# A change to a kernel

A Trainium2 kernel in Tile. Each change is traced through the code before it is run; then its result is given, and at the end why.

## The inputs

From the reference program:

~~~python
D_MODEL = 1024
BATCH = 1
SEQ = 256
DEPTH = 1
CHUNK = 64
Q_BLOCK = 2 * CHUNK
HEAD_DIM = 64
CONV_CH = 256
CONV_W = 3
SB_HEADS = 6
FOX_HEADS = 6
SB_DIM = SB_HEADS * HEAD_DIM
FOX_DIM = FOX_HEADS * HEAD_DIM
D_MIX = CONV_CH + SB_DIM + FOX_DIM
D_IN = 3 * CONV_CH + 3 * SB_DIM + 3 * FOX_DIM + FOX_HEADS
N_MOD = 6
N_EXPERTS = 32
TOP_K = 4
D_EXPERT = D_MODEL
SWIGLU_ALPHA = 1.702
SWIGLU_LIMIT = 7.0
EPS = 1e-6
kernel_name = 'hybrid_conv_stickbreak_fox_moe_adaln'
_drawn_inputs = setup_inputs
def setup_inputs(seed: int = 0) -> dict:
    key = jax.random.key(seed)
    ks = jax.random.split(key, 24)
    nrm = jax.random.normal
    f32 = jnp.float32
    L, D, E = DEPTH, D_MODEL, N_EXPERTS
    return {
        'x': nrm(ks[0], (BATCH, SEQ, D), f32),
        'c': nrm(ks[1], (BATCH, D), f32),
        'norm1_g': 1.0 + 0.05 * nrm(ks[2], (L, D), f32),
        'w_ada': 0.5 * D ** -0.5 * nrm(ks[3], (L, D, N_MOD * D), f32),
        'b_ada': 0.02 * nrm(ks[4], (L, N_MOD * D), f32),
        'w_in': D ** -0.5 * nrm(ks[5], (L, D, D_IN), f32),
        'conv_w': CONV_W ** -0.5 * nrm(ks[6], (L, CONV_W, CONV_CH), f32),
        'sb_q_g': 1.0 + 0.05 * nrm(ks[7], (L, HEAD_DIM), f32),
        'sb_k_g': 1.0 + 0.05 * nrm(ks[8], (L, HEAD_DIM), f32),
        'fox_q_g': 1.0 + 0.05 * nrm(ks[9], (L, HEAD_DIM), f32),
        'fox_k_g': 1.0 + 0.05 * nrm(ks[10], (L, HEAD_DIM), f32),
        'fox_f_b': 2.0 + 0.5 * nrm(ks[11], (L, FOX_HEADS), f32),
        'out_norm_g': 1.0 + 0.05 * nrm(ks[12], (L, D_MIX), f32),
        'w_out': D_MIX ** -0.5 * nrm(ks[13], (L, D_MIX, D), f32),
        'norm2_g': 1.0 + 0.05 * nrm(ks[14], (L, D), f32),
        'router_w': D ** -0.5 * nrm(ks[15], (L, D, E), f32),
        'router_b': 0.01 * nrm(ks[16], (L, E), f32),
        'w_mlp1': D ** -0.5 * nrm(ks[17], (L, E, D, 2 * D_EXPERT), f32),
        'b_mlp1': 0.01 * nrm(ks[18], (L, E, 2 * D_EXPERT), f32),
        'w_mlp2': D_EXPERT ** -0.5 * nrm(ks[19], (L, E, D_EXPERT, D), f32),
        'b_mlp2': 0.01 * nrm(ks[20], (L, E, D), f32),
    }
def setup_inputs(seed=0):
    import zlib
    import numpy as np
    out = dict(_drawn_inputs(seed))
    spreads = {}
    factors = {'sb_q_g': 5.896,
     'sb_k_g': 6.644,
     'fox_q_g': 6.262,
     'fox_k_g': 5.046,
     'router_b': 3.484,
     'b_mlp1': 28.214,
     'b_mlp2': 34.867}
    for name, (base, spread) in spreads.items():
        noise = np.random.default_rng([zlib.crc32(name.encode()), seed]).standard_normal(out[name].shape)
        drawn = base * np.exp(spread * noise) if base else spread * noise
        out[name] = __import__('jax').numpy.asarray(drawn.astype(out[name].dtype))
    for name, factor in factors.items():
        out[name] = (out[name] * factor).astype(out[name].dtype)
    return out
~~~

## The kernel

This version passes the check below. Parts that the changes do not touch are left out, as marked.

~~~python
from contextlib import ExitStack
import concourse.bass as bass
import concourse.tile as tile
from concourse import mybir
from concourse.masks import make_identity
from concourse._compat import with_exitstack
F32 = mybir.dt.float32
F32R = mybir.dt.float32r
BF16 = mybir.dt.bfloat16
I32 = mybir.dt.int32
U32 = mybir.dt.uint32
AF = mybir.ActivationFunctionType
# ... lines 13 to 15 left out
P = 128
D = 1024
KD = D // P
S = 256
NT = S // P
NE = 32
TOPK = 4
HD = 64
# ... lines 24 to 64 stand in the diff
        return psB.tile([P, 512], F32, tag="J", name=name)
    def pb(name):
        return psB.tile([P, 512], F32, tag="B", name=name)
    def mm(out, lhsT, rhs, start, stop):
        nc.tensor.matmul(out, lhsT, rhs, start=start, stop=stop, skip_group_check=True)
    def mm3(out, lhsT, rhs, start, stop):
# ... lines 71 to 81 stand in the diff
    def view(pair, pattern, **kw):
        return tuple(t.rearrange(pattern, **kw) for t in pair)
    nc.scalar.preload_act_table_set("natural_log_exp_and_others")
    p1 = const.tile([P, NP1], F32, name="p1")
# ... lines 86 to 93 stand in the diff
    for i in range(3):
        r = slice(i * NE, (i + 1) * NE)
# ... lines 96 to 102 stand in the diff
    NFX = masks[:, 10:13, :]
    nc.vector.memset(nones, -1.0)
    nc.vector.memset(zero, 0.0)
    def keep(out, src, fill, sign, op):
        nc.gpsimd.affine_select(out=out, in_=src, compare_op=op, fill=fill, base=0,
                                pattern=[[-sign, P]], channel_multiplier=sign)
    LE = const.tile([P, P], F32, name="LE")
    keep(LE, ones, 0.0, -1, ALU.is_ge)
# ... lines 111 to 113 left out
    keep(ONGT[:, 1, :], ones, 0.0, 1, ALU.is_gt)
    GT = ONGT[:, 1, :]
    for t, sign, op in ((NSB, -1, ALU.is_gt), (NFX, 1, ALU.is_ge)):
        nc.vector.memset(t[:, 1, :], 0.0)
        for b in (0, 2):
            keep(t[:, b, :], zero, BIG, sign, op)
# ... lines 120 to 126 stand in the diff
    SELE = const.tile([P, NE], F32, name="SELE")
    for j in range(4):
        r = slice(32 * j, 32 * j + 32)
        nc.vector.tensor_copy(SELE[r, :], ident[r, r])
    SEL6 = SELE[:, 0:6]
    slots = const.tile([P, S], F32, name="slots")
# ... lines 133 to 139 stand in the diff
    nc.vector.memset(epsc, EPS)
# ... lines 141 to 265 stand in the diff
        q, k = qk[0][:, 2 * pair, :], qk[0][:, 2 * pair + 1, :]
        ps = pa(f"sb{pair}")
        for blk in range(2):
            for j in range(2):
                r = slice(64 * j, 64 * j + 64)
                if blk == 0:
                    mm(ps[:, j, 0:256], k[r, 0:P], q[r, :], True, False)
# ... lines 273 to 279 stand in the diff
        nc.vector.scalar_tensor_tensor(r, z, 0.0, e, op0=ALU.max, op1=ALU.add)
        for b in (0, 2):
            blk_ = r[:, :, b * P:(b + 1) * P]
            nc.vector.tensor_mul(blk_, blk_, LT.rearrange("p (o s) -> p o s", o=1).to_broadcast([P, 2, P]))
        return ps, e, r
    def sb_weights(ps, e, r):
        for j in range(2):
            mm(ps[:, j, 0:384], NGE, r[:, j, :], False, False)
            mm(ps[:, j, P:S], nones, r[:, j, 256:384], False, True)
        for j in range(2):
            nc.vector.tensor_tensor(e[:, j, :], ps[:, j, 0:384], NSB.rearrange("p b s -> p (b s)"), op=ALU.add)
        nc.scalar.activation(e, e, AF.Exp)
        return e
    def values(w, chunk):
        ps = pb(f"pv{chunk}")
        head = 2 * (chunk - 2)
        for t in range(NT):
            for j in range(2):
                o = ps[64 * j:64 * j + 64, 0:256] if t == 0 else ps[64 * j:64 * j + 64, P:S]
                rhs = w[:, j, 0:256] if t == 0 else w[:, j, 256:384]
                mm(o, v[:, t, (head + j) * HD:(head + j + 1) * HD], rhs, t == 0, t == 1)
        sq = t4o(f"hn{chunk}")
        nc.scalar.copy(sq[:, 512:512 + S], ps[:, 0:S])
        nc.scalar.activation(sq[:, 0:S], sq[:, 512:512 + S], AF.Square)
        return sq
    def head_norm(sq, chunk):
        ps = pb(f"hnps{chunk}")
        mm(ps[:, 0:S], BD, sq[:, 0:S], True, True)
        rsqrt_mean(sq[:, 256:256 + S], ps[:, 0:S], HD)
        nc.vector.scalar_tensor_tensor(yT[:, chunk, :], sq[:, 512:512 + S], p1[:, C_ON + chunk:C_ON + chunk + 1],
# ... lines 310 to 320 stand in the diff
        for t in range(NT):
            mm(ps[:, 8 * t:8 * t + 6], part[:, t * P:(t + 1) * P], SEL6, True, True)
        f = sm.tile([P, NT, 6], F32, tag="f", name="f")
        g = sm.tile([P, NT, 6], F32, tag="f", name="g")
        nc.vector.tensor_tensor(f, ps[:, 0:16].rearrange("p (t n) -> p t n", t=NT)[:, :, 0:6],
                                p1[:, C_FB:C_FB + 6].rearrange("p (o n) -> p o n", o=1).to_broadcast([P, NT, 6]),
                                op=ALU.add)
        nc.scalar.activation(g, f, AF.Abs)
        nc.scalar.activation(g, g, AF.Exp, scale=-1.0)
        nc.scalar.activation(g, g, AF.Ln, bias=1.0)
# ... lines 331 to 337 stand in the diff
            for t in range(NT):
                nc.vector.tensor_scalar(fa[:, j, t, :], LE, logf[:, t, 2 * pair + j:2 * pair + j + 1], None, op0=ALU.mult)
        ps = pa(f"fx{pair}")
        for blk in range(2):
            for j in range(2):
                r = slice(64 * j, 64 * j + 64)
# ... lines 344 to 353 left out
        for j in range(2):
# ... lines 355 to 358 left out
            for b, cols in ((0, slice(0, P)), (1, slice(P, 384))):
                nc.scalar.activation(w[:, j, cols], w[:, j, cols], AF.Exp, bias=st[:, j, 0, b:b + 1],
                                     accum_out=st[:, j, 1, b:b + 1])
# ... lines 362 to 365 left out
    def fox_weights(tt, w, pair):
        ps = pa(f"fxT{pair}")
        wT = tt[:, 0:768].rearrange("p (h s) -> p h s", h=2)
        for j in range(2):
            for b in range(3):
                nc.tensor.transpose(ps[:, j, b * P:(b + 1) * P], w[:, j, b * P:(b + 1) * P], ident)
        nc.scalar.copy(wT, ps[:, :, 0:384])
        return wT
    def conv_taps(ps, b):
        tt = t4o(f"cvt{b}")
        nc.scalar.copy(tt[:, 0:S], ps[:, 0:S])
        vp = tt[:, 256:256 + S + 2]
        nc.vector.memset(vp[:, 0:2], 0.0)
        nc.vector.tensor_mul(vp[:, 2:], tt[:, 0:S], ps[:, S:2 * S])
        cw = p1[:, C_CW + 3 * b:C_CW + 3 * b + 3]
        y = sm.tile([P, S], F32, tag="part", name=f"cy{b}")
        nc.vector.tensor_scalar(y, vp[:, 0:S], cw[:, 0:1], None, op0=ALU.mult)
        nc.vector.scalar_tensor_tensor(y, vp[:, 1:S + 1], cw[:, 1:2], y, op0=ALU.mult, op1=ALU.add)
        nc.vector.scalar_tensor_tensor(y, vp[:, 2:S + 2], cw[:, 2:3], y, op0=ALU.mult, op1=ALU.add)
        return y
    def conv_out(ps, y, b):
        sq = t4o(f"hn{b}")
# ... lines 388 to 415 stand in the diff
            ops[t] = pa(f"op{t}")
        ps = ops[t]
        for i, k in enumerate(ks):
            for n in ns:
                mm(ps[:, n, :], yT[:, k, t * P:(t + 1) * P], wo[k // 2][:, k % 2, n * 512:(n + 1) * 512],
                   first and i == 0, last and i == len(ks) - 1)
    be = const.tile([3 * NE, NB], BF16, name="be")
    def biases(i, n):
        cs = slice(2 * D * i, 2 * D * i + n)
        raw = load(be_d[:, cs], f"be{i}", 3 * NE)[:, 0:n]
        nc.scalar.copy(be[:, cs], raw)
# ... lines 427 to 498 stand in the diff
    idf = const.tile([P, NT, 8], F32, name="idf")
    tw = const.tile([P, NT, 8], F32, name="tw")
    rs = const.tile([P, NT, 3], F32, name="rs")
    mask = const.tile([P, NT, NE], F32, name="mask")
    gate = const.tile([P, NT, NE], F32, name="gate")
    ss2 = const.tile([P, NT, 2], F32, name="ss2")
# ... lines 505 to 544 stand in the diff
        for i in range(TOPK):
            one = idf[:, t, i:i + 1]
            if i == 0:
                nc.vector.tensor_scalar(mask[:, t, :], iote, one, None, op0=ALU.is_equal)
            else:
                nc.vector.scalar_tensor_tensor(mask[:, t, :], iote, one, mask[:, t, :], op0=ALU.is_equal, op1=ALU.add)
    def gates(t):
        nc.vector.tensor_scalar(rs[:, t, 0:1], top[:, t, 0:1], -1.0, None, op0=ALU.mult)
        nc.scalar.activation(tw[:, t, 0:TOPK], top[:, t, 0:TOPK], AF.Exp, bias=rs[:, t, 0:1],
                             accum_out=rs[:, t, 1:2])
        nc.vector.reciprocal(rs[:, t, 2:3], rs[:, t, 1:2])
        nc.vector.tensor_scalar(tw[:, t, 0:TOPK], tw[:, t, 0:TOPK], rs[:, t, 2:3], None, op0=ALU.mult)
        for i in range(TOPK):
            one = idf[:, t, i:i + 1]
            w = tw[:, t, i:i + 1]
            if i == 0:
                nc.vector.tensor_scalar(gate[:, t, :], iote, one, w, op0=ALU.is_equal, op1=ALU.mult)
            else:
# ... lines 563 to 582 stand in the diff
    mm(ps[:, NE:2 * NE], ones, mask[:, 0, :], True, False)
    mm(ps[:, NE:2 * NE], LE, mask[:, 1, :], False, True)
    pos = const.tile([P, NT, NE], F32, name="pos")
    nc.vector.tensor_tensor(pos, ps[:, 0:NT * NE].rearrange("p (t n) -> p t n", t=NT), mask, op=ALU.mult)
    ps = pb("cnt")
    for t in range(NT):
        mm(ps[0:1, 0:NE], ones[:, 0:1], mask[:, t, :], t == 0, t == NT - 1)
    cnt = const.tile([1, NE], I32, name="cnt")
    kept = {64: 0, 96: 256, 224: 768}
    kept_o = t4o("kept")
    kept_160 = const.tile([P, KD * 64], F32, name="kept_160")
    w1s, w2s = {}, {}
    todo = [(e, i) for e in range(NE) for i in range(12)]
# ... lines 596 to 603 stand in the diff
        for t in range(NT):
            at = slots[:, base:base + m].rearrange("p (o c) -> p o c", o=1).to_broadcast([P, len(es), m])
            nc.vector.tensor_tensor(oh[:, t], at, bcast(pos[:, t, es[0]:es[0] + len(es)], m), op=ALU.is_equal)
    def gather(xg, oh, w, name):
        ps = pa(f"xg{name}").rearrange("p b m -> p (b m)")
        for k in range(KD):
# ... lines 610 to 620 left out
        ps = pb(f"og{name}")
# ... lines 622 to 627 left out
    def first(e, G, xg, m, name, a=None):
        n = 512 * m // P
        u = pj(f"u{name}")
        jobs = [(ident3[:, e:e + 1].to_broadcast([3 * NE, m]), be[:, G * D:(G + 1) * D])]
        for k in range(KD):
            jobs.append((xg[:, k], w1s[e][4 * G + k // 2][:, k % 2 * D:(k % 2 + 1) * D]))
        for i, (lhsT, w) in enumerate(jobs):
            w, c = inner(w, m)
# ... lines 636 to 642 stand in the diff
        ln = a[:, 0:n]
        nc.vector.tensor_scalar(gl, u[:, 0:n], 7.0, None, op0=ALU.min)
        nc.scalar.activation(sg, gl, AF.Sigmoid, scale=1.702)
        nc.vector.tensor_scalar(ln, u[:, n:2 * n], 7.0, -7.0, op0=ALU.min, op1=ALU.max)
        nc.vector.scalar_tensor_tensor(ln, ln, 1.0, gl, op0=ALU.add, op1=ALU.mult)
        nc.vector.tensor_mul(ln, ln, sg)
        return ln
    def turned(ln, m, aT, name):
        n = 512 * m // P
        ps = pb(f"aT{name}")
        for j in range(n // P):
            nc.tensor.transpose(ps[:, j * P:(j + 1) * P], ln[:, j * P:(j + 1) * P], ident)
        nc.scalar.copy(aT.rearrange("p j s -> p (j s)"), ps[:, 0:n])
    def second(e, aT, m, name):
        n = D * m // P
        ps = pj(f"o{name}")
# ... lines 659 to 677 left out
    def more_first(e, base, m):
# ... lines 679 to 681 left out
        a, xg = ov[:, 128:384], ov[:, 384:384 + KD * m].rearrange("p (k e c) -> p k e c", k=KD, e=1)
# ... lines 683 to 686 left out
    def more_second(e, base, m):
# ... lines 688 to 697 left out
        aT = kept_at(base, m)
# ... lines 699 to 710 left out
            if blocks[1:]:
                if_more(n_e, body, e, blocks[1:])
    ready = {}
# ... lines 714 to 720 stand in the diff
                gates(t)
        onehot(oh, 0, CAP, [e, e + 1])
        for t in range(NT):
            nc.vector.tensor_tensor(og[:, t], oh[:, t], bcast(gate[:, t, e:e + 2], CAP), op=ALU.mult)
        gather(xg, oh, 2 * CAP, e)
# ... lines 726 to 732 stand in the diff
    for e in range(NE):
        if e:
            prefetch(4)
        xg, sc = ready.pop(e)
        aT = [sm.tile([P, 2, P], F32, tag="aT", bufs=4, name=f"aT{e}_{G}") for G in range(2)]
# ... lines 738 to 747 stand in the diff
        turned(a, CAP, aT[1], f"{e}_1")
        ps = second(e, aT, CAP, str(e))
        if e % 2 == 0:
            o = t4o(f"o{e}")
        for h in range(2):
            r = slice(64 * h, 64 * h + 64)
            nc.vector.tensor_mul(o[64 * (e % 2):64 * (e % 2) + 64, 512 * h:512 * h + 512], ps[r, :], g2[r, :])
# ... lines 755 to 759 left out
def _layout(inp):
    import numpy as np
    f = {k: np.asarray(v) for k, v in inp.items()}
    def cols(v, n=P):
        return v.reshape(-1, n).T
    def rows(v, n):
        return np.broadcast_to(v.reshape(1, -1), (P, n))
    def pad(v):
        return np.concatenate([v, np.zeros((P - v.shape[0], v.shape[1]), np.float32)], 0)
    w_in = f["w_in"][0]
    twice = lambda v: np.concatenate([v, v]).reshape(P, 1)
    fw = np.concatenate([w_in[:, 3072:], np.zeros((D, 26), np.float32)], axis=1)
    fw = fw.reshape(KD, P, 32).transpose(1, 0, 2).reshape(P, KD * 32)
    p1 = np.concatenate([
        cols(f["c"][0]), cols(f["norm1_g"][0]), cols(f["norm2_g"][0]), cols(f["out_norm_g"][0]),
# ... lines 775 to 785 stand in the diff
    for m in range(2):
        q0 = 768 + m * 1152
        for pr in range(3):
            pick += [(q0 + 128 * pr, 128), (q0 + 384 + 128 * pr, 128)]
    pick += [(768 + 768, 384), (1920 + 768, 384)]
    pick += [(256, 128), (512, 128), (384, 128), (640, 128), (0, 256)]
    win = np.concatenate([w_in[:, a:a + n] for a, n in pick], axis=1)
# ... lines 793 to 799 stand in the diff
        "w2": f["w_mlp2"][0].reshape(NE, 4, 2, P, D).transpose(0, 1, 3, 2, 4).reshape(NE, 4, P, CH),
    }
def kernel(**inputs):
    import numpy as np
    import concourse.bacc as bacc
    from concourse.bass_utils import run_bass_kernel_spmd
    arrays = {f"in_{k}": np.ascontiguousarray(v) for k, v in _layout(inputs).items()}
    nc = bacc.Bacc("TRN2", target_bir_lowering=False, num_devices=1)
    args = [nc.dram_tensor(k, v.shape, mybir.dt.from_np(v.dtype), kind="ExternalInput").ap() for k, v in arrays.items()]
    args.append(nc.dram_tensor("out", (S, D), F32, kind="ExternalOutput").ap())
# ... lines 810 to 813 left out
~~~

## The check

Each version is built for the chip and then run in the instruction-level simulator with its race detector on. The run must end, and the outputs must be finite and agree with the reference within bounds. A version can fail by a data race, a semaphore race, a deadlock, NaN or inf, wrong values, a read of memory that it has not written, or a refusal by the build. The simulator fills memory that was never written with NaN and refuses most reads of bytes that still belong to an earlier tile. Tile gives a tile its slot at its first write; tiles of one tag take their slots in the order in which the code first writes them, while other ready work may be reordered; a deadlock over slots is found when the kernel is built.

## Change 1, to the kernel above

~~~diff
--- before.py
+++ after.py
@@ -24,41 +24,35 @@
 EPS = 1e-6
 BIG = -1.0e30
 CH = 2048
-SLOTS = 10
-HIGH = 4
-ATT = 2
-RING = SLOTS + HIGH + ATT
+KINDS = {"l": 5, "h": 8, "x": 2, "c": 3}
+RING = "xcclhhhhhhcxhhllll"
 CAP = 64
 MORE = ((64, 32), (96, 64), (160, 64), (224, 32))
 C_C, C_N1, C_N2, C_ON, C_CW, C_G = 0, 8, 16, 24, 32, 38
-C_FB, C_RB, C_BC, C_BA, C_FW = 42, 48, 80, 128, 384
-NP1 = C_FW + KD * 32
+C_FB, C_RB, C_BC = 42, 48, 80
+NP1 = 128
 NB = 3 * D
 def bcast(ap, n):
     return ap.rearrange("p (a o) -> p a o", o=1).to_broadcast([ap.shape[0], ap.shape[1], n])
 @with_exitstack
-def trunk(ctx: ExitStack, tc: tile.TileContext, x_d, p1_d, rw_d, be_d, ada_d, win_d, wout_d, w1_d, w2_d, out_d):
+def trunk(ctx: ExitStack, tc: tile.TileContext, x_d, p1_d, p2_d, be_d, ada_d, win_d, wout_d, w1_d, w2_d, out_d):
     nc = tc.nc
     const = ctx.enter_context(tc.tile_pool(name="const", bufs=1))
-    ring = ctx.enter_context(tc.tile_pool(name="ring", bufs=SLOTS))
-    tmp = ctx.enter_context(tc.tile_pool(name="tmp", bufs=3))
+    ring = ctx.enter_context(tc.tile_pool(name="ring", bufs=2))
+    tmp = ctx.enter_context(tc.tile_pool(name="tmp", bufs=2))
     sm = ctx.enter_context(tc.tile_pool(name="sm", bufs=2))
     psA = ctx.enter_context(tc.tile_pool(name="psA", bufs=2, space=PSUM))
     psB = ctx.enter_context(tc.tile_pool(name="psB", bufs=2, space=PSUM))
-    def big(name):
-        return ring.tile([P, CH], F32, tag="w", name=name)
-    def high(name):
-        return ring.tile([P, CH], F32, tag="h", bufs=HIGH, name=name)
-    def att(name):
-        return ring.tile([P, CH], F32, tag="a", bufs=ATT, name=name)
-    def early(name, dtype=F32):
-        t = big(name)
-        nc.vector.tensor_copy(t[:, 0:1].bitcast(dtype), ones[:, 0:1])
-        return t
+    def big(kind, name):
+        return ring.tile([P, CH], F32, tag=kind, bufs=KINDS[kind], name=name)
     def t4(name):
-        return tmp.tile([P, 1024], F32, tag="t4", name=name)
+        return tmp.tile([P, 1024], F32, tag="t4", bufs=1, name=name)
+    def t2k(name, dtype=F32):
+        return tmp.tile([P, 512], dtype, tag="t2", name=name)
     def t4o(name):
         return tmp.tile([P, 1024], F32, tag="o", name=name)
+    def t1k(name):
+        return sm.tile([P, 256], F32, tag="aT", bufs=4, name=name)
     def pa(name):
         return psA.tile([P, 2, 512], F32, tag="A", name=name)
     def pj(name):
@@ -71,11 +65,11 @@
         for i, j in ((0, 0), (0, 1), (1, 0)):
             mm(out, lhsT[i].bitcast(F32R), rhs[j].bitcast(F32R), start and i + j == 0, stop and i == 1)
     def load(src, name, p=P):
-        t = big(name)[0:p, 0:src.shape[1]]
+        t = big("l", name)[0:p, 0:src.shape[1]]
         nc.sync.dma_start(t, src)
         return t
     def split(t, name):
-        hi, lo = high(f"{name}h"), high(f"{name}l")
+        hi, lo = big("h", f"{name}h"), big("h", f"{name}l")
         nc.scalar.copy(hi.bitcast(F32R), t)
         nc.vector.tensor_tensor(lo.bitcast(F32R), t, hi, op=ALU.subtract)
         return hi, lo
@@ -86,8 +80,9 @@
     nc.scalar.dma_start(p1, p1_d)
     xr = const.tile([P, NT, D], F32, name="xr")
     nc.sync.dma_start(xr, x_d.rearrange("(t p) d -> p t d", p=P))
-    rw = const.tile([P, KD * NE], F32, name="rw")
-    nc.scalar.dma_start(rw, rw_d)
+    fw, ba, rw = (t1k(n) for n in ("fw", "ba", "rw"))
+    for i, t in enumerate((fw, ba, rw)):
+        nc.scalar.dma_start(t, p2_d[i])
     ident = const.tile([P, P], F32, name="ident")
     make_identity(nc, ident)
     ident3 = const.tile([3 * NE, NE], BF16, name="ident3")
@@ -96,7 +91,7 @@
         nc.vector.tensor_copy(ident3[r, :], ident[r, r])
     ones = const.tile([P, P], F32, name="ones")
     nc.vector.memset(ones, 1.0)
-    masks = big("masks").rearrange("p (n c) -> p n c", c=P)
+    masks = big("c", "masks").rearrange("p (n c) -> p n c", c=P)
     nones, LT, NGE, zero, BD = (masks[:, i, :] for i in range(5))
     ONGT = masks[:, 5:7, :]
     NSB = masks[:, 7:10, :]
@@ -120,7 +115,7 @@
     nc.vector.memset(BD, 0.0)
     nc.vector.memset(BD[0:64, 0:64], 1.0)
     nc.vector.memset(BD[64:128, 64:128], 1.0)
-    SEL = const.tile([P, P], F32, name="SEL")
+    SEL = const.tile([P, 1], F32, name="SEL")
     nc.vector.memset(SEL, 0.0)
     for j in range(4):
         nc.vector.memset(SEL[32 * j:32 * j + 1, :], 1.0)
@@ -133,7 +128,7 @@
     iote = const.tile([P, NE], F32, name="iote")
     for t, base in ((slots, 1), (iote, 0)):
         n = t.shape[1]
-        ints = tmp.tile([P, 1024], I32, tag="t4", name=f"iota{base}")[:, 0:n]
+        ints = t2k(f"iota{base}", I32)[:, 0:n]
         nc.gpsimd.iota(ints, pattern=[[1, n]], base=base, channel_multiplier=0)
         nc.vector.tensor_copy(t, ints)
     epsc = const.tile([P, 1], F32, name="epsc")
@@ -141,125 +136,103 @@
     def rsqrt_mean(out, in_, n):
         nc.scalar.activation(out, in_, AF.Ln, scale=1.0 / n, bias=epsc)
         nc.scalar.activation(out, out, AF.Exp, scale=-0.5)
-    hTh = early("hTh", F32R).rearrange("p (k s) -> p k s", k=KD)
-    hTl = early("hTl", F32R).rearrange("p (k s) -> p k s", k=KD)
-    hT2 = (hTh, hTl)
-    qk = [early(n).rearrange("p (i s) -> p i s", s=S) for n in ("qkSB", "qkFX")]
-    v = early("v").rearrange("p (t n) -> p t n", t=NT)
-    yT = early("yT").rearrange("p (k s) -> p k s", k=KD)
+    hT2 = tuple(big("c", f"hT{i}").rearrange("p (k s) -> p k s", k=KD) for i in "hl")
     ada, win, wout = {}, {}, {}
-    order = [(ada, 4 * m + c) for c in range(4) for m in (0, 1)]
-    order.insert(4, (win, 0))
-    rest = [(ada, 8 + c) for c in range(4)] + [(ada, 4 * m + c) for c in range(4) for m in (3, 4)]
-    rest += [(ada, 20 + c) for c in range(4)]
-    order.append((win, 6))
-    for c in (1, 7, 2, 3, 8, 4, 5, 9, 10, 11):
-        order += [(win, c), rest.pop(0)]
-    for c in range(4):
-        order += [(wout, c)] + rest[:2]
-        rest = rest[2:]
-    for kind, c in order:
-        src, name = {id(ada): (ada_d, "ada"), id(win): (win_d, "win"), id(wout): (wout_d, "wo")}[id(kind)]
-        kind[c] = load(src[c], f"{name}{c}")
+    order = "a0 a4 w0 a1 a5 w6 a2 a6 w1 w7 a3 a7 w2 w3 a8 a12 w4 a9 a16 w5 a10 a13 w8 a11 a17 w9 a14 a18 w10 a15 a19 w11 a20 a21 a22 a23 o0 o1 o2 o3"
+    for one in order.split():
+        kind, src = {"a": (ada, ada_d), "w": (win, win_d), "o": (wout, wout_d)}[one[0]]
+        c = int(one[1:])
+        kind[c] = load(src[c], one)
     silu = const.tile([P, KD], F32, name="silu")
     nc.scalar.activation(silu, p1[:, C_C:C_C + KD], AF.Exp, scale=-1.0)
     nc.vector.tensor_scalar(silu, silu, 1.0, None, op0=ALU.add)
     nc.vector.reciprocal(silu, silu)
     nc.vector.tensor_mul(silu, silu, p1[:, C_C:C_C + KD])
-    def ada_pe(c):
+    def ada_pe(c, ps):
         w = ada[c].rearrange("p (k n) -> p k n", k=KD)
-        ps = pj(f"adaps{c}")
         for h in range(2):
             for j in range(4):
                 k = 2 * j + h
-                mm(ps[32 * j:32 * j + 32, :256], silu[:, k:k + 1].to_broadcast([P, 32]), w[:, k, :], h == 0, h == 1)
-        part = sm.tile([P, 256], F32, tag="part", name=f"part{c}")
-        nc.scalar.copy(part, ps[:, :256])
-        return part, SEL
-    def ada_pool(c):
+                mm(ps[32 * j:32 * j + 32, :], silu[:, k:k + 1].to_broadcast([P, 32]), w[:, k, :], h == 0, h == 1)
+    def ada_dve(c):
         w = ada[c].rearrange("p (k n) -> p k n", k=KD)
-        nc.gpsimd.tensor_tensor(w, w, bcast(silu, 256), op=ALU.mult)
-        for k in (4, 2):
-            nc.gpsimd.tensor_tensor(w[:, 0:k], w[:, 0:k], w[:, k:2 * k], op=ALU.add)
         part = sm.tile([P, 256], F32, tag="partp", bufs=3, name=f"part{c}")
-        nc.gpsimd.tensor_tensor(part, w[:, 0], w[:, 1], op=ALU.add)
-        return part, ones
-    def ada_cols(m, c, cols, part):
-        part, add = part
-        ps = pb(f"ac{m}_{c}")
+        nc.vector.tensor_scalar(part, w[:, 0], silu[:, 0:1], None, op0=ALU.mult)
+        for k in range(1, KD):
+            nc.vector.scalar_tensor_tensor(part, w[:, k], silu[:, k:k + 1], part, op0=ALU.mult, op1=ALU.add)
+        return part
+    def ada_cols(m, c, cols, ps, part, add):
         for j in range(2):
-            mm(ps[:, j:j + 1], part[:, j * P:(j + 1) * P], add[:, 0:1], True, True)
+            mm(ps[:, j:j + 1], part[:, j * P:(j + 1) * P], add, True, True)
         b = C_BC + 8 * m + 2 * c
-        nc.vector.tensor_tensor(cols[:, 2 * c:2 * c + 2], ps[:, 0:2], p1[:, b:b + 2], op=ALU.add)
-    def ada_rows(row, part):
-        part, add = part
-        ps = pb(f"row{row}")
-        mm(ps[:, :256], add, part, True, False)
-        mm(ps[:, :256], ident[:, row:row + 1].to_broadcast([P, P]), p1[:, C_BA:C_BA + 256], False, True)
-        return ps[:, :256]
+        nc.vector.tensor_tensor(cols[:, 2 * c:2 * c + 2], ps, p1[:, b:b + 2], op=ALU.add)
     def one_plus(s, gain, c):
         cs = slice(2 * c, 2 * c + 2)
         nc.vector.scalar_tensor_tensor(s[:, cs], s[:, cs], 1.0, p1[:, gain + 2 * c:gain + 2 * c + 2],
                                        op0=ALU.add, op1=ALU.mult)
-    def rstd(src, t, name):
-        ss = sm.tile([P, 1], F32, tag="ss", name=f"{name}ss{t}")
-        junk = t4(f"{name}j{t}")
-        nc.scalar.activation(junk, src[:, t, :], AF.Square, accum_out=ss)
+    xn = big("x", "xn").rearrange("p (t d) -> p t d", t=NT)
+    hT = big("x", "hT").rearrange("p (k s) -> p k s", k=KD)
+    for t in range(NT):
+        ss = sm.tile([P, 1], F32, tag="ss", name=f"n1ss{t}")
+        nc.scalar.activation(t4(f"n1j{t}"), xr[:, t, :], AF.Square, accum_out=ss)
         rsqrt_mean(ss, ss, D)
-        return ss
-    xn = att("xn").rearrange("p (t d) -> p t d", t=NT)
-    for t in range(NT):
-        r = rstd(xr, t, "n1")
-        nc.vector.tensor_scalar(xn[:, t, :], xr[:, t, :], r, None, op0=ALU.mult)
+        nc.vector.tensor_scalar(xn[:, t, :], xr[:, t, :], ss, None, op0=ALU.mult)
     t1 = const.tile([P, KD], F32, name="t1")
     s1 = const.tile([P, KD], F32, name="s1")
-    hT = att("hT").rearrange("p (k s) -> p k s", k=KD)
-    for c in range(4):
-        ada_cols(0, c, t1, ada_pe(c))
-        ada_cols(1, c, s1, ada_pe(4 + c))
+    def modulation1(c, fill):
+        tr = pb(f"hTps{c}").rearrange("p (k s) -> p k s", k=2)
+        for i in range(2):
+            for t in range(NT):
+                k = 2 * c + i
+                nc.tensor.transpose(tr[:, i, t * P:(t + 1) * P], xn[:, t, k * P:(k + 1) * P], ident)
+        ps = pa(f"adaps{c}")[:, :, 0:256]
+        part = t2k(f"part{c}").rearrange("p (m n) -> p m n", m=2)
+        for m in range(2):
+            ada_pe(4 * m + c, ps[:, m, :])
+        nc.scalar.copy(part, ps)
+        fill()
+        ac = pb(f"ac{c}")
+        for m, cols in ((0, t1), (1, s1)):
+            ada_cols(m, c, cols, ac[:, 2 * m:2 * m + 2], part[:, m, :], SEL)
         one_plus(s1, C_N1, c)
-        for k in (2 * c, 2 * c + 1):
-            ps = pb(f"hTps{k}")
-            for t in range(NT):
-                nc.tensor.transpose(ps[:, t * P:(t + 1) * P], xn[:, t, k * P:(k + 1) * P], ident)
-            nc.vector.tensor_scalar(hT[:, k, :], ps[:, :S], s1[:, k:k + 1], t1[:, k:k + 1],
-                                    op0=ALU.mult, op1=ALU.add)
-            nc.scalar.copy(hTh[:, k, :].bitcast(F32R), hT[:, k, :])
-            nc.vector.tensor_tensor(hTl[:, k, :].bitcast(F32R), hT[:, k, :], hTh[:, k, :], op=ALU.subtract)
+        for i in range(2):
+            k = 2 * c + i
+            nc.vector.tensor_scalar(hT[:, k, :], tr[:, i, :], s1[:, k:k + 1], t1[:, k:k + 1], op0=ALU.mult, op1=ALU.add)
+            nc.scalar.copy(hT2[0][:, k, :].bitcast(F32R), hT[:, k, :])
+            nc.vector.tensor_tensor(hT2[1][:, k, :].bitcast(F32R), hT[:, k, :], hT2[0][:, k, :], op=ALU.subtract)
     gains = const.tile([P, 4], F32, name="gains")
     nc.vector.tensor_copy(gains, p1[:, C_G:C_G + 4])
     for j in (0, 2):
         nc.vector.tensor_scalar(gains[:, j:j + 1], p1[:, C_G + j:C_G + j + 1], HD ** -0.5, None, op0=ALU.mult)
-    def win_chunk(c):
-        return view(split(win[c], f"win{c}"), "p (k n) -> p k n", k=KD)
+    class Proj:
+        def __init__(self, c, ps=None):
+            self.c, self.ps = c, pj(f"pr{c}") if ps is None else ps
+            self.w = view(split(win[c], f"win{c}"), "p (k n) -> p k n", k=KD)
+            self.k = 0
+        def steps(self, n=KD):
+            a, b = (hT2, self.w) if 6 <= self.c <= 8 else (self.w, hT2)
+            for k in range(self.k, self.k + n):
+                for j in range(2):
+                    mm3(self.ps[:, j * S:(j + 1) * S], [x[:, k, j * P:(j + 1) * P] for x in a], [x[:, k, :] for x in b],
+                        k == 0 and j == 0, k == KD - 1)
+            self.k += n
+            return self.ps
     def proj(c):
-        w = win_chunk(c)
-        ps = pj(f"pr{c}")
-        for k in range(KD):
-            for j in range(2):
-                mm3(ps[:, j * S:(j + 1) * S], [a[:, k, j * P:(j + 1) * P] for a in w], [a[:, k, :] for a in hT2],
-                    k == 0 and j == 0, k == KD - 1)
-        return ps
-    def v_cols(c):
-        w = win_chunk(c)
-        ps = pj(f"vps{c}")
-        for t in range(NT):
-            for k in range(KD):
-                mm3(ps[:, t * S:(t + 1) * S], [a[:, k, t * P:(t + 1) * P] for a in hT2], [a[:, k, :] for a in w],
-                    k == 0, k == KD - 1)
+        return Proj(c).steps()
+    def v_cols(ps, c):
         at = (c - 6) * S
         nc.scalar.copy(v[:, :, at:at + S], ps.rearrange("p (t n) -> p t n", t=NT))
     def qk_norm(ps, i):
-        sq = t4(f"qksq{i}")
-        nc.scalar.activation(sq[:, 0:512], ps, AF.Square)
+        sq = t2k(f"qksq{i}")
+        nc.scalar.activation(sq, ps, AF.Square)
         ps2 = pb(f"qkss{i}")
-        mm(ps2, BD, sq[:, 0:512], True, True)
-        rsqrt_mean(sq[:, 512:1024], ps2, HD)
+        mm(ps2, BD, sq, True, True)
+        rsqrt_mean(sq, ps2, HD)
         mixer, pair = i // 3, i % 3
         for j in range(2):
             nc.vector.scalar_tensor_tensor(qk[mixer][:, 2 * pair + j, :], ps[:, j * S:(j + 1) * S],
                                            gains[:, 2 * mixer + j:2 * mixer + j + 1],
-                                           sq[:, 512 + j * S:512 + (j + 1) * S], op0=ALU.mult, op1=ALU.mult)
+                                           sq[:, j * S:(j + 1) * S], op0=ALU.mult, op1=ALU.mult)
     def two(t):
         return t[:, 0:768].rearrange("p (h s) -> p h s", h=2), t[:, 1024:1792].rearrange("p (h s) -> p h s", h=2)
     def sb_scores(pair):
@@ -273,7 +246,7 @@
                 else:
                     mm(ps[:, j, 256:384], k[r, P:S], q[r, P:S], False, True)
         z = ps[:, :, 0:384]
-        e, r = two(att(f"sbt{pair}"))
+        e, r = two(big("h", f"sbt{pair}"))
         nc.scalar.activation(e, z, AF.Abs)
         nc.scalar.activation(e, e, AF.Exp, scale=-1.0)
         nc.scalar.activation(e, e, AF.Ln, bias=1.0)
@@ -310,11 +283,11 @@
                                        sq[:, 256:256 + S], op0=ALU.mult, op1=ALU.mult)
     logf = const.tile([P, NT, 6], F32, name="logf")
     def forget_gate():
-        ps = pj("flog")
+        ps = pb("flog")
         for h in range(2):
             for j in range(4):
                 k = 2 * j + h
-                mm(ps[32 * j:32 * j + 32, :S], p1[:, C_FW + 32 * k:C_FW + 32 * k + 32], hT[:, k, :], h == 0, h == 1)
+                mm(ps[32 * j:32 * j + 32, :S], fw[:, 32 * k:32 * k + 32], hT[:, k, :], h == 0, h == 1)
         part = sm.tile([P, 256], F32, tag="part", name="flogp")
         nc.scalar.copy(part, ps[:, :S])
         ps = pb("flogt")
@@ -331,7 +304,7 @@
         nc.vector.scalar_tensor_tensor(logf, f, 0.0, g, op0=ALU.min, op1=ALU.subtract)
     def fox_scores(pair):
         q, k = qk[1][:, 2 * pair, :], qk[1][:, 2 * pair + 1, :]
-        tt = att(f"fxt{pair}")
+        tt = big("h", f"fxt{pair}")
         fa = tt[:, 0:512].rearrange("p (j t s) -> p j t s", j=2, t=2)
         w = tt[:, 1024:1792].rearrange("p (h s) -> p h s", h=2)
         for j in range(2):
@@ -388,28 +361,41 @@
         nc.vector.tensor_mul(sq[:, 512:512 + S], y, ps[:, b * S:(b + 1) * S])
         nc.scalar.activation(sq[:, 0:S], sq[:, 512:512 + S], AF.Square)
         return sq
-    g1 = sm.tile([P, D], F32, tag="xg", name="g1")
-    wo = {}
-    def gate_row(c):
-        nc.scalar.copy(g1[:, 256 * c:256 * c + 256], ada_rows(c, ada_pe(8 + c)))
+    g1 = sm.tile([P, D], F32, tag="xg", bufs=1, name="g1")
+    g2 = const.tile([P, 512], F32, name="g2")
+    g2q = const.tile([P, 256], F32, name="g2q")
     t2 = const.tile([P, KD], F32, name="t2")
     s2 = const.tile([P, KD], F32, name="s2")
-    def norm2_cols(c):
-        ada_cols(3, c, t2, ada_pool(12 + c))
-        ada_cols(4, c, s2, ada_pool(16 + c))
+    parts = {}
+    def rows(m, c):
+        ps = pb(f"adaps{m}{c}")[:, 0:256]
+        ada_pe(4 * m + c, ps)
+        parts[m, c] = sm.tile([P, 256], F32, tag="part", name=f"part{m}{c}")
+        nc.scalar.copy(parts[m, c], ps)
+    def gate_row(m, c):
+        ps = pb(f"row{m}{c}")[:, 0:256]
+        row = c if m == 2 else 4 + c
+        mm(ps, SEL.to_broadcast([P, P]), parts.pop((m, c)), True, False)
+        mm(ps, ident[:, row:row + 1].to_broadcast([P, P]), ba, False, True)
+        if m == 2:
+            nc.scalar.copy(g1[:, 256 * c:256 * c + 256], ps)
+        else:
+            r = slice(0, 64) if c < 2 else slice(64, 128)
+            nc.scalar.copy(g2[r, 256 * (c % 2):256 * (c % 2) + 256], ps[r, :])
+            nc.scalar.copy(g2q[32 * c:32 * c + 32, :], ps[32 * c:32 * c + 32, :])
+    def cols2(m, c):
+        parts[m, c] = ada_dve(4 * m + c)
+    def mod2(c):
+        ps = pb(f"ac2{c}")
+        for i, (m, cols) in enumerate(((3, t2), (4, s2))):
+            ada_cols(m, c, cols, ps[:, 2 * i:2 * i + 2], parts.pop((m, c)), ones[:, 0:1])
         one_plus(s2, C_N2, c)
     def gated(c):
         for k in range(2):
             wk = wout[c][:, k * D:(k + 1) * D]
             nc.vector.tensor_mul(wk, wk, g1)
         wo[c] = wout[c].rearrange("p (k n) -> p k n", k=2)
-    g2 = const.tile([P, 512], F32, name="g2")
-    g2q = const.tile([P, 256], F32, name="g2q")
-    def gate2(c):
-        row = ada_rows(4 + c, ada_pe(20 + c))
-        r = slice(0, 64) if c < 2 else slice(64, 128)
-        nc.scalar.copy(g2[r, 256 * (c % 2):256 * (c % 2) + 256], row[r, :])
-        nc.scalar.copy(g2q[32 * c:32 * c + 32, :], row[32 * c:32 * c + 32, :])
+    wo = {}
     ops = {}
     def out_proj(t, ks, first=False, last=False, ns=(0, 1)):
         if t not in ops:
@@ -427,72 +413,100 @@
         for p in (2 * NE, NE):
             nc.vector.tensor_tensor(raw[0:p], raw[0:p], be[0:p, cs], op=ALU.subtract)
             nc.scalar.copy(be[0:p, cs], raw[0:p])
-    a0 = proj(0)
+    two_ps = pa("pr17")
+    ready = [Proj(0)]
+    def fill(n):
+        for p in ready:
+            p.steps(2 * n - p.k)
+    modulation1(0, lambda: None)
+    modulation1(1, lambda: fill(1))
+    ready.append(Proj(6))
+    modulation1(2, lambda: fill(2))
+    ready += [Proj(1, two_ps[:, 0, :]), Proj(7, two_ps[:, 1, :])]
+    modulation1(3, lambda: fill(3))
+    qk = [big(k, n).rearrange("p (i s) -> p i s", s=S) for k, n in (("x", "qkSB"), ("h", "qkFX"))]
+    v = big("x", "v").rearrange("p (t n) -> p t n", t=NT)
+    yT = big("h", "yT").rearrange("p (k s) -> p k s", k=KD)
+    for t in (qk[1], yT):
+        nc.vector.tensor_copy(t[:, 0, 0:1], ones[:, 0:1])
+    for p in (ready[i] for i in (0, 2, 1, 3)):
+        p.steps(2)
     forget_gate()
-    v_cols(6)
-    qk_norm(a0, 0)
-    a1 = proj(1)
-    b0 = sb_scores(0)
-    v_cols(7)
-    qk_norm(a1, 1)
-    c0 = sb_weights(*b0)
-    gate_row(0)
+    qk_norm(ready[0].ps, 0)
+    v_cols(ready[1].ps, 6)
+    qk_norm(ready[2].ps, 1)
+    v_cols(ready[3].ps, 7)
     a2 = proj(2)
-    b1 = sb_scores(1)
-    d0 = values(c0, 2)
-    gate_row(1)
+    s0 = sb_scores(0)
+    rows(2, 0)
+    cols2(3, 0)
     a3 = proj(3)
+    s1_ = sb_scores(1)
     qk_norm(a2, 2)
-    c1 = sb_weights(*b1)
+    gate_row(2, 0)
+    rows(2, 1)
+    w0 = sb_weights(*s0)
+    cols2(4, 0)
+    a4 = proj(4)
+    qk_norm(a3, 3)
+    d0 = values(w0, 2)
+    gate_row(2, 1)
+    rows(2, 2)
+    mod2(0)
+    w1 = sb_weights(*s1_)
+    s2_ = sb_scores(2)
+    cols2(3, 1)
+    a5 = proj(5)
     head_norm(d0, 2)
-    gate_row(2)
-    v_cols(8)
-    b2 = sb_scores(2)
-    qk_norm(a3, 3)
-    d1 = values(c1, 3)
-    gate_row(3)
-    a4 = proj(4)
-    c2 = sb_weights(*b2)
+    qk_norm(a4, 4)
+    d1 = values(w1, 3)
+    f0 = fox_scores(0)
+    gate_row(2, 2)
+    rows(2, 3)
+    w2 = sb_weights(*s2_)
+    cols2(4, 1)
+    a8 = proj(8)
     head_norm(d1, 3)
-    e0 = fox_scores(0)
-    norm2_cols(0)
-    a5 = proj(5)
-    d2 = values(c2, 4)
-    qk_norm(a4, 4)
-    w0 = fox_weights(*e0, 0)
-    norm2_cols(1)
-    p9 = proj(9)
+    qk_norm(a5, 5)
+    v_cols(a8, 8)
+    d2 = values(w2, 4)
+    gate_row(2, 3)
+    mod2(1)
+    f1 = fox_scores(1)
+    x0 = fox_weights(*f0, 0)
+    cols2(3, 2)
+    a9 = proj(9)
     head_norm(d2, 4)
-    e1 = fox_scores(1)
-    qk_norm(a5, 5)
-    f0 = values(w0, 5)
-    y0 = conv_taps(p9, 0)
-    norm2_cols(2)
-    p10 = proj(10)
-    w1 = fox_weights(*e1, 1)
-    head_norm(f0, 5)
-    e2 = fox_scores(2)
-    y1 = conv_taps(p10, 1)
-    norm2_cols(3)
-    p11 = proj(11)
-    f1 = values(w1, 6)
+    d3 = values(x0, 5)
+    y0 = conv_taps(a9, 0)
+    f2 = fox_scores(2)
+    x1 = fox_weights(*f1, 1)
+    cols2(4, 2)
+    cols2(3, 3)
+    a10 = proj(10)
+    head_norm(d3, 5)
+    d4 = values(x1, 6)
+    y1 = conv_taps(a10, 1)
+    mod2(2)
+    x2 = fox_weights(*f2, 2)
+    cols2(4, 3)
+    a11 = proj(11)
+    head_norm(d4, 6)
+    d5 = values(x2, 7)
+    mod2(3)
     for c in range(4):
         gated(c)
-    w2 = fox_weights(*e2, 2)
-    g = conv_out(p11, y0, 0)
+    d6 = conv_out(a11, y0, 0)
+    head_norm(d5, 7)
     out_proj(0, (2, 3), first=True)
-    head_norm(f1, 6)
-    head_norm(g, 0)
-    g = conv_out(p11, y1, 1)
-    f2 = values(w2, 7)
+    head_norm(d6, 0)
+    d7 = conv_out(a11, y1, 1)
     out_proj(0, (4, 5))
-    head_norm(g, 1)
-    head_norm(f2, 7)
-    out_proj(0, (6, 0, 1, 7), last=True)
+    head_norm(d7, 1)
+    out_proj(0, (6, 7, 0, 1), last=True)
     biases(0, 2 * D)
     biases(1, D)
     xn2 = const.tile([P, NT, D], F32, name="xn2")
-    h2T = big("h2T").rearrange("p (k s) -> p k s", k=KD)
     lg = const.tile([P, NT, NE], F32, name="lg")
     top = const.tile([P, NT, 8], F32, name="top")
     idx = const.tile([P, NT, 8], U32, name="idx")
@@ -505,40 +519,40 @@
     def residual(t, n):
         cs = slice(512 * n, 512 * n + 512)
         nc.vector.tensor_add(xr[:, t, cs], xr[:, t, cs], ops[t][:, n, :])
-        junk = t4(f"n2j{t}{n}")[:, 0:512]
+        junk = t2k(f"n2j{t}{n}")
         nc.scalar.activation(junk, xr[:, t, cs], AF.Square, accum_out=ss2[:, t, n:n + 1])
+    rstd2 = const.tile([P, NT], F32, name="rstd2")
     def norm2(t):
-        ss = sm.tile([P, 1], F32, tag="ss", name=f"ss2{t}")
-        nc.vector.tensor_add(ss, ss2[:, t, 0:1], ss2[:, t, 1:2])
-        rsqrt_mean(ss, ss, D)
-        nc.scalar.activation(xn2[:, t, 0:512], xr[:, t, 0:512], AF.Copy, scale=ss)
-        nc.vector.tensor_scalar(xn2[:, t, 512:D], xr[:, t, 512:D], ss, None, op0=ALU.mult)
-    def modulated(t):
+        r = rstd2[:, t:t + 1]
+        nc.vector.tensor_add(r, ss2[:, t, 0:1], ss2[:, t, 1:2])
+        rsqrt_mean(r, r, D)
+        nc.scalar.activation(xn2[:, t, 0:512], xr[:, t, 0:512], AF.Copy, scale=r)
+        nc.vector.tensor_scalar(xn2[:, t, 512:D], xr[:, t, 512:D], r, None, op0=ALU.mult)
+    h2T = {}
+    def turned2(t):
+        h2T[t] = t4o(f"h2T{t}").rearrange("p (k s) -> p k s", k=KD)
         for b in range(2):
             ps = pb(f"h2ps{t}{b}")
             for i in range(4):
                 k = 4 * b + i
-                nc.tensor.transpose(ps[:, i * P:(i + 1) * P], xn2[:, t, k * P:(k + 1) * P], ident)
-            for i in range(4):
-                k = 4 * b + i
-                o = h2T[:, k, t * P:(t + 1) * P]
-                if i % 2:
-                    nc.vector.tensor_scalar(o, ps[:, i * P:(i + 1) * P], s2[:, k:k + 1], t2[:, k:k + 1],
-                                            op0=ALU.mult, op1=ALU.add)
-                else:
-                    nc.scalar.activation(o, ps[:, i * P:(i + 1) * P], AF.Identity, scale=s2[:, k:k + 1],
-                                         bias=t2[:, k:k + 1])
+                nc.tensor.transpose(ps[:, i * P:(i + 1) * P], xr[:, t, k * P:(k + 1) * P], ident)
+            o = h2T[t][:, 4 * b:4 * b + 4, :]
+            ps = ps.rearrange("p (k s) -> p k s", k=4)
+            if b:
+                nc.vector.tensor_copy(o, ps)
+            else:
+                nc.scalar.copy(o, ps)
     def route(t):
         ps = pb(f"lg{t}")
         for h in range(2):
             for j in range(4):
                 k = 4 * h + j
-                mm(ps[32 * j:32 * j + 32, 0:P], rw[:, NE * k:NE * (k + 1)], h2T[:, k, t * P:(t + 1) * P], h == 0, h == 1)
+                mm(ps[32 * j:32 * j + 32, 0:P], rw[:, NE * k:NE * (k + 1)], h2T[t][:, k, :], h == 0, h == 1)
         part = sm.tile([P, 256], F32, tag="part", name=f"lgp{t}")
         nc.scalar.copy(part[:, 0:P], ps[:, 0:P])
         ps = pb(f"lgt{t}")
         mm(ps[:, 0:NE], part[:, 0:P], SELE, True, True)
-        nc.vector.tensor_tensor(lg[:, t, :], ps[:, 0:NE], p1[:, C_RB:C_RB + NE], op=ALU.add)
+        nc.vector.scalar_tensor_tensor(lg[:, t, :], ps[:, 0:NE], rstd2[:, t:t + 1], rc, op0=ALU.mult, op1=ALU.add)
         nc.vector.max(top[:, t, :], lg[:, t, :])
         nc.vector.max_index(idx[:, t, :], top[:, t, :], lg[:, t, :])
         nc.vector.tensor_copy(idf[:, t, :], idx[:, t, :])
@@ -563,20 +577,28 @@
                 gi = sm.tile([P, NE], F32, tag="gi", name=f"gi{t}{i}")
                 nc.vector.tensor_scalar(gi, iote, one, w, op0=ALU.is_equal, op1=ALU.mult)
                 nc.vector.tensor_add(gate[:, t, :], gate[:, t, :], gi)
+    rc = const.tile([P, NE], F32, name="rc")
+    ps = pb("rc")
+    for k in range(KD):
+        mm(ps[:, 0:NE], t2[:, k:k + 1].to_broadcast([P, P]), rw[:, NE * k:NE * (k + 1)], k == 0, k == KD - 1)
+    nc.vector.tensor_tensor(rc, ps[:, 0:NE], p1[:, C_RB:C_RB + NE], op=ALU.add)
+    rwk = rw.rearrange("p (k n) -> p k n", k=KD)
+    nc.vector.tensor_tensor(rwk, rwk, bcast(s2, NE), op=ALU.mult)
     for n in range(2):
         residual(0, n)
+    out_proj(1, range(KD), True, True, (0,))
+    turned2(0)
     norm2(0)
-    out_proj(1, range(KD), True, True, (0,))
-    modulated(0)
     residual(1, 0)
     out_proj(1, range(0, 4), True, False, (1,))
     route(0)
     out_proj(1, range(4, KD), False, True, (1,))
     residual(1, 1)
+    turned2(1)
+    for c in range(4):
+        rows(5, c)
+        gate_row(5, c)
     norm2(1)
-    for c in range(4):
-        gate2(c)
-    modulated(1)
     route(1)
     ps = pb("pos")
     mm(ps[:, 0:NE], LE, mask[:, 0, :], True, True)
@@ -596,8 +618,7 @@
     def prefetch(n):
         for _ in range(min(n, len(todo))):
             e, i = todo.pop(0)
-            at = (12 * e + i) % RING
-            t = (high if at < HIGH else att if at < HIGH + ATT else big)(f"we{e}_{i}")
+            t = big(RING[(12 * e + i) % len(RING)], f"we{e}_{i}")
             nc.sync.dma_start(t, w1_d[e, i] if i < 8 else w2_d[e, i - 8])
             (w1s if i < 8 else w2s).setdefault(e, []).append(t)
     def onehot(oh, base, m, es):
@@ -636,7 +657,7 @@
             for q in range(P // m):
                 mm(u[m * q:m * q + m, 0:2 * n].rearrange("p (s n) -> p s n", s=2), lhsT, w[:, q // c, q % c],
                    i == 0, i == KD)
-        t = t4(f"sw{name}")
+        t = t2k(f"sw{name}")
         gl, sg = t[:, 0:n], t[:, n:2 * n]
         if a is None:
             a = sm.tile([P, 256], F32, tag="partp", bufs=3, name=f"a{name}")
@@ -714,7 +735,7 @@
     def prepare(e):
         oh = sm.tile([P, NT, 2, CAP], F32, tag="part", name=f"oh{e}")
         og = sm.tile([P, NT, 2, CAP], F32, tag="partp", bufs=3, name=f"og{e}")
-        xg = sm.tile([P, KD, 2, CAP], F32, tag="xg", name=f"xg{e}")
+        xg = sm.tile([P, KD, 2, CAP], F32, tag="xg", bufs=1, name=f"xg{e}")
         sc = sm.tile([P, S], F32, tag="sc", name=f"sc{e}")
         if e == 0:
             for t in range(NT):
@@ -726,7 +747,7 @@
         slots_first(sc, og, e)
         for i in range(2):
             ready[e + i] = xg[:, :, i, :], sc
-    prefetch(RING)
+    prefetch(len(RING))
     prepare(0)
     nc.vector.tensor_copy(cnt, ps[0:1, 0:NE])
     late = None
@@ -738,10 +759,10 @@
         a = first(e, 0, xg, CAP, f"{e}_0")
         if late:
             scatter(*late)
+        turned(a, CAP, aT[0], f"{e}_0")
+        a = first(e, 1, xg, CAP, f"{e}_1")
         if e % 2 and e + 1 < NE:
             prepare(e + 1)
-        turned(a, CAP, aT[0], f"{e}_0")
-        a = first(e, 1, xg, CAP, f"{e}_1")
         n_e = nc.values_load(cnt[0:1, e:e + 1], min_val=0, max_val=S)
         if_more(n_e, more_first, e)
         prefetch(8)
@@ -775,11 +796,12 @@
         f["conv_w"][0].reshape(3, 2, P).transpose(2, 1, 0).reshape(P, 6),
         twice(f["sb_q_g"][0]), twice(f["sb_k_g"][0]), twice(f["fox_q_g"][0]), twice(f["fox_k_g"][0]),
         rows(f["fox_f_b"][0], 6), rows(f["router_b"][0], NE),
-        cols(f["b_ada"][0]), pad(f["b_ada"][0].reshape(6, 4, 256)[2::3].reshape(8, 256)), fw,
+        cols(f["b_ada"][0]),
     ], axis=1)
     b1 = f["b_mlp1"][0].reshape(NE, 4, 256, 2).transpose(0, 1, 3, 2).reshape(NE, 2 * D)
     be = np.concatenate([np.concatenate([b1, f["b_mlp2"][0]], axis=1)] * 3)
     rw = f["router_w"][0].reshape(KD, P, NE).transpose(1, 0, 2).reshape(P, KD * NE)
+    ba = pad(f["b_ada"][0].reshape(6, 4, 256)[2::3].reshape(8, 256))
     w1 = f["w_mlp1"][0].reshape(NE, KD // 2, 2, P, 2, 2, 256, 2)
     w1 = w1.transpose(0, 4, 1, 3, 2, 5, 7, 6).reshape(NE, 8, P, CH)
     pick = []
@@ -793,7 +815,7 @@
     def blocks(w, n):
         return w.reshape(KD, P, -1, n).transpose(2, 1, 0, 3).reshape(-1, P, KD * n)
     return {
-        "x": f["x"][0], "p1": p1, "rw": rw, "be": be,
+        "x": f["x"][0], "p1": p1, "p2": np.stack([fw, ba, rw]), "be": be,
         "ada": blocks(f["w_ada"][0], 256), "win": blocks(win, 256),
         "wout": f["w_out"][0].reshape(4, 2, P, D).transpose(0, 2, 1, 3).reshape(4, P, CH),
         "w1": w1,
~~~

### Trace

1. Hunks in diff order.
- Constants: ring tags become `l` 5, `h` 8, `x` 2, `c` 3 slots of 8 KiB; `RING` has 18 letters; `NP1` drops to 128.
- Pools: `t4` 1 slot, new `t2` 2 × [P,512], `o` 2 slots, `t1k` on tag `aT` (4 slots).
- `load` uses `l`, `split` uses `h`.
- `fw`, `ba`, `rw` are loaded from `p2_d` into `aT` tiles.
- `masks` moves to `c`; `SEL` is [P,1]; the iota scratch moves to `t2`.
- `hT2` on `c`; new load order of 40 chunks; `ada_dve` replaces `ada_pool`; `xn`, `hT` on `x`; `modulation1` uses tags B and A; class `Proj`; `qk_norm` on `t2`.
- `sbt`, `fxt` move to `h`; `flog` to tag B, reading `fw`.
- `g1` has 1 slot; new `rows`, `gate_row`, `cols2`, `mod2`.
- New attention schedule; `qkSB`, `v` on `x`; `qkFX`, `yT` on `h`.
- `turned2` transposes raw `xr` into `o` tiles; `route` scales by `rstd2` and adds `rc`.
- `rc` is formed, `rw` is scaled by `s2`; `rows(5, c)` comes after `turned2(1)`.
- `prefetch` by letter; `sw` on `t2`; `xg` 1 slot; `prepare` moves later; the host stacks `p2`.

2. Space. Ring 16 → 18 slots is +16 KiB. `tmp` goes from 3×4 + 3×4 = 24 KiB to 4 + 2×2 + 2×4 = 16 KiB, −8. `xg` −4 KiB, `p1` 2560 → 512 bytes, const `rw` −1 KiB, `SEL` about −0.5 KiB. With the new const tiles `rc` and `rstd2` the net growth is about 0.7 KiB; the total cannot be formed from the printed lines. PSUM stays A 2×2 + J 2 + B 2 = 8 banks. `RING` holds x 2, c 3, l 5, h 8, matching `KINDS`.

3. Start of the kernel, slots. Does `h` overflow? `Proj(0)`, `Proj(6)`, `Proj(1)`, `Proj(7)` hold 8 `h` tiles. `qkFX` and `yT` are first written by `tensor_copy(t[:, 0, 0:1], ...)` and need two more. The final `p.steps(2)` of `Proj(0)` (k = 6, 7) needs only `hT2` from `modulation1(3)` and its `pr0` tile, which already has its slot, so `win0h/l` are released and the two copies proceed. On `x`: `qkSB` takes the slot of `xn` after the last `hTps3` transpose; `v` takes that of `hT` after `forget_gate()`, which precedes `v_cols`. On A the first writes run adaps0..3, then `pr17` in `fill(3)`, after `nc.scalar.copy(part, ps)`. On B, `tr` and `ac` are the two live tiles per `c`. No cycle here.

4. PSUM flags in `Proj.steps`. `start` holds only at `k == 0 and j == 0`. The Trainium skill, "PSUM — Partial Sum Buffer", states that a first matmul clears the written-bits of its whole bank in the quadrants it writes and that later groups on disjoint columns, issued without `start`, overwrite. `two_ps[:, 0, :]` and `two_ps[:, 1, :]` are separate banks, so interleaving `Proj(1)` and `Proj(7)` clears nothing of the other. In `modulation1`, `ps[:, m, :]` is bank m, each quadrant started at `h == 0`. Sums are intact.

5. Middle of the `l` ring. Consumption order after `w7`, `a7`: w2, a8, a12, w3, a9, a16, w4, a10, a13, w5, a11, a17, w8, a14, w9, a18, a15, w10, a19, w11. Load order: w2 w3 a8 a12 w4 a9 a16 w5 a10 a13 w8 a11 a17 w9 a14 a18 w10 a15 a19 w11. When a8 is needed only w3 sits ahead unconsumed; for a16, w4; for a13, w5; for a17, w8; for a15, w10. One slot of five is blocked at most. `partp` peaks at three (chunks 14, 18, 15) before `mod2(2)`, equal to `bufs=3`. `h` holds `qkFX`, `yT`, at most three score tiles and one weight pair, 7 of 8. This stretch runs through.

6. Tail of the `l` ring. The order ends `w11 a20 a21 a22 a23 o0 o1 o2 o3`. After a19 and w11 are released, a20, a21, a22, a23 and o0 occupy all five slots. Who frees a slot for o1?
- a20 is read only by `ada_pe(4 * m + c, ps)` in `rows(5, 0)`, whose matmuls write `pb("adaps50")`. Tiles of tag B are first written in code order, and `h2ps00` of `turned2(0)` comes before `adaps50`. `h2ps00` is written by a transpose of `xr[:, 0, ...]`, which follows `residual(0, n)`: `tensor_add(xr[:, t, cs], xr[:, t, cs], ops[t][:, n, :])`. That reads the finished `op0`. a21 to a23 lie behind the same line through `adaps51` to `adaps53`.
- `op0` is first written by `out_proj(0, (2, 3), first=True)`, whose operand is `wo[k // 2]` = `wo[1]`, that is o1.
- o0 is read by `out_proj(0, (6, 7, 0, 1), last=True)` at k = 0, 1. These matmuls accumulate into the same columns of `op0` after k = 2, 3, so o0 cannot be released before o1 has been read.
The cycle: o1 needs an `l` slot; a20 to a23 are freed only after `op0` is complete; o0 is freed only after `op0` has started; `op0` starts with o1. All four `wout` chunks and four `ada` chunks would need more than five slots under this order. No reordering of ready work breaks it, since both the B order and the accumulation order are fixed. This is a deadlock over slots on every schedule.

7. Router rewrite. `lg = ps * rstd2 + rc`, with `ps` = xr·(s2∘rw) and `rc` = t2·rw + router_b, equals the modulated form. The `rc` matmuls read `rw` before `tensor_tensor(rwk, rwk, bcast(s2, NE))` rewrites it, an order Tile tracks. `rstd2[:, t]` is written in `norm2(t)` ahead of `route(t)` for t = 0 and 1. The `scalar_tensor_tensor` has one PSUM tensor input, which is legal. In `turned2` ScalarE evacuates the b = 0 tile and VectorE the b = 1 tile, two banks.

8. Smaller moves. `rsqrt_mean(sq, ps2, HD)` overwrites `sq` after `mm(ps2, BD, sq, ...)` has read it. `sw` needs 2n = 512 columns at m = 64 and `t2k` has 512. `fw`, `ba`, `rw` are [128,256] each, so `np.stack` fits; `C_BC` + 48 = 128 = `NP1`. `rc`, `qk`, `v`, `yT` are bound before the calls that use them. With `xg` at one slot, `prepare(e + 1)` now follows both `first(e, ·)` readers of the old pair. The tag of `ov` in `more_first`, which decides whether `o` with 2 slots suffices beside `kept_o`, is in lines left out.

9. Weighing. Steps 2 to 5, 7 and 8 show no illegal operand and no earlier cycle. Step 6 gives a slot cycle on tag `l` that holds on every schedule and is met while the kernel is built, before any value is computed. The open question on tag `o` lies later and would be of the same kind. The forecast is a deadlock: o1 waits for a slot held by a20 to a23 and o0.

Verdict before the run: it deadlocks (chance of passing: 3 in 100).

### Result

The version deadlocked.

~~~text
DeadlockException: Deadlock detected!
Tile o1_218 (needed by I-219, InstDMACopy from kernel.py::69) is waiting for a slot of tag 'l' of pool 'ring' (bufs=5); all of that tag's slots are held by a20_208, a21_210, a22_212, a23_214, o0_216.
Tile we1_1_1852 (needed by I-1853, InstDMACopy from kernel.py::622) is waiting for a slot of tag 'h' of pool 'ring' (bufs=8); all of that tag's slots are held by we0_4_1834, we0_5_1836, we0_6_1838, we0_7_1840, we0_8_1842, we0_9_1844, we1_0_1850, yT_574.
Tile we1_6_2416 (needed by I-2417, InstDMACopy from kernel.py::622) is waiting for a slot of tag 'x' of pool 'ring' (bufs=2); all of that tag's slots are held by we0_0_1826, we0_11_1848.
Tile we1_7_2418 (needed by I-2419, InstDMACopy from kernel.py::622) is waiting for a slot of tag 'c' of pool 'ring' (bufs=3); all of that tag's slots are held by we0_10_1846, we0_1_1828, we0_2_1830.
If the tiles on a line above must be live at the same time, raise bufs= for their tag or give some of them another tag.
  line 832, in kernel: with tile.TileContext(nc) as tc:
~~~

## Trying a fix

Step 6 found this cycle: `o1_218` waits for tag `l`, whose five slots are held by `a20_208`, `a21_210`, `a22_212`, `a23_214` and `o0_216`. The new `order` string has to load the `wout` chunks first, as their readers come first.

~~~diff
--- before.py
+++ after.py
@@ -139,5 +139,5 @@
     hT2 = tuple(big("c", f"hT{i}").rearrange("p (k s) -> p k s", k=KD) for i in "hl")
     ada, win, wout = {}, {}, {}
-    order = "a0 a4 w0 a1 a5 w6 a2 a6 w1 w7 a3 a7 w2 w3 a8 a12 w4 a9 a16 w5 a10 a13 w8 a11 a17 w9 a14 a18 w10 a15 a19 w11 a20 a21 a22 a23 o0 o1 o2 o3"
+    order = "a0 a4 w0 a1 a5 w6 a2 a6 w1 w7 a3 a7 w2 w3 a8 a12 w4 a9 a16 w5 a10 a13 w8 a11 a17 w9 a14 a18 w10 a15 a19 w11 o0 o1 o2 o3 a20 a21 a22 a23"
     for one in order.split():
         kind, src = {"a": (ada, ada_d), "w": (win, win_d), "o": (wout, wout_d)}[one[0]]
~~~

o0 to o3 and a20 fill the five `l` slots. Both output projections can then finish, which frees four slots for a21 to a23 and `be0`; `rows(5, c)` frees the rest. No tile grows. The main risk is a fault the first one hid: `o` now has two slots beside `kept_o`, the left-out `ov` tile may share that tag, and the whole SBUF total is not printed. A pass is more likely than not. Chance of passing: 72 in 100.

The patched version passed the check.

The run confirms that the order of loads was the fault, and that the `ov` tile and the SBUF total, which the forecast left open, hide no second one; the patched version was not run on a chip. The patch cures the fault and keeps all slot counts. It gives up early loading of `a21` to `a23`: each now waits until `out_proj(1, ...)` has read a `wout` chunk for the last time. Calling `rows(5, c)` and `gate_row(5, c)` ahead of `gated(c)` is another place.

## Why change 1 failed

The deciding rule is the check's: tiles of one tag are first written in code order. The slot count is the code's.

Before the change the loads used tag `w` with ten slots, which `masks`, `hTh`, `hTl`, `qkSB`, `qkFX`, `v`, `yT` and, later, `h2T` shared. `norm2_cols(3)` frees `ada` chunks 15 and 19 without waiting for a `wout` chunk, and the last readers of the shared tiles other than `yT` and the later `h2T` do not wait for one either. The four `wout` chunks, `ada` chunks 20 to 23 and `yT` then take nine slots, so all four `wout` chunks could be resident while chunks 20 to 23 still waited for the late `gate2(c)`.

On a chip. The build stops while the instructions are being ordered, so no program exists and nothing reaches a chip.

The trace in hindsight. Step 6 decided it and holds: it named the waiter and all five holders before the run. Step 8 rested on left-out lines for tag `o` and left the question open. The patched version keeps two `o` slots and passes, so that doubt is no second fault in the simulator. It also keeps the code of steps 3, 4 and 7 and the middle of the load order in step 5, which supports those closings for the simulator only.

To carry over. When a load ring is shrunk or its order rewritten, walk the tail of the order: for each load, list the tiles that would still hold the tag's slots, which need not be the loads just before it, and check that at least one of them can be released without that load or a later one, through data, accumulation order or another tag's first-write order.
